# A change to a kernel

A Trainium2 kernel in Tile for eight cores. Each change is traced through the code before it is run; then its result is given, and at the end why.

## The inputs

From the reference program:

~~~python
D_MODEL = 2048
BATCH = 1
SEQ = 256
DEPTH = 2
BLOCK_Q = 128
RMS_EPS = 1e-6
ROPE_THETA = 10000.0
MASK_VALUE = -1e30
DA_HEADS = 8
DA_QK_DIM = 128
DA_V_DIM = 2 * DA_QK_DIM
DA_WIDTH = DA_HEADS * DA_V_DIM
LAMBDA_STD = 0.1
SB_HEADS = 16
SB_HEAD_DIM = 128
SB_WIDTH = SB_HEADS * SB_HEAD_DIM
SEGMENT_SIZES = (
    2 * DA_HEADS * DA_QK_DIM,
    2 * DA_HEADS * DA_QK_DIM,
    DA_WIDTH,
    DA_WIDTH,
    SB_WIDTH,
    SB_WIDTH,
    SB_WIDTH,
    SB_WIDTH,
    D_MODEL,
    D_MODEL,
)
IN_COLS = sum(SEGMENT_SIZES)
kernel_name = "hybrid_diffattn_stickbreaking_gated"
_drawn_inputs = setup_float32
def setup_float32(seed: int = 0) -> dict:
    key = jax.random.key(0)
    ks = jax.random.split(key, 13)
    f32 = jnp.float32
    x = jax.random.normal(ks[0], (BATCH, SEQ, D_MODEL), f32)
    norm_gain = 1.0 + 0.02 * jax.random.normal(ks[1], (DEPTH, D_MODEL), f32)
    w_in = jax.random.normal(ks[2], (DEPTH, D_MODEL, IN_COLS), f32) * D_MODEL ** -0.5
    qk_q_gain = 1.0 + 0.02 * jax.random.normal(ks[3], (DEPTH, DA_QK_DIM), f32)
    qk_k_gain = 1.0 + 0.02 * jax.random.normal(ks[4], (DEPTH, DA_QK_DIM), f32)
    lambda_q1 = LAMBDA_STD * jax.random.normal(ks[5], (DEPTH, DA_QK_DIM), f32)
    lambda_k1 = LAMBDA_STD * jax.random.normal(ks[6], (DEPTH, DA_QK_DIM), f32)
    lambda_q2 = LAMBDA_STD * jax.random.normal(ks[7], (DEPTH, DA_QK_DIM), f32)
    lambda_k2 = LAMBDA_STD * jax.random.normal(ks[8], (DEPTH, DA_QK_DIM), f32)
    subln_gain = 1.0 + 0.02 * jax.random.normal(ks[9], (DEPTH, DA_V_DIM), f32)
    w_branch_a = jax.random.normal(ks[10], (DEPTH, DA_WIDTH, D_MODEL), f32) * DA_WIDTH ** -0.5
    w_branch_b = jax.random.normal(ks[11], (DEPTH, SB_WIDTH, D_MODEL), f32) * SB_WIDTH ** -0.5
    w_out = jax.random.normal(ks[12], (DEPTH, D_MODEL, D_MODEL), f32) * D_MODEL ** -0.5
    return {"x": x, "norm_gain": norm_gain, "w_in": w_in,
            "qk_q_gain": qk_q_gain, "qk_k_gain": qk_k_gain,
            "lambda_q1": lambda_q1, "lambda_k1": lambda_k1,
            "lambda_q2": lambda_q2, "lambda_k2": lambda_k2,
            "subln_gain": subln_gain, "w_branch_a": w_branch_a,
            "w_branch_b": w_branch_b, "w_out": w_out}
def setup_float32(seed=0):
    import zlib
    import numpy as np
    out = dict(_drawn_inputs(seed))
    spreads = {}
    factors = {'norm_gain': 3.514,
     'qk_q_gain': 8.0,
     'qk_k_gain': 8.0,
     'lambda_k2': 7.793,
     'subln_gain': 8.0}
    for name, (base, spread) in spreads.items():
        noise = np.random.default_rng([zlib.crc32(name.encode()), seed]).standard_normal(out[name].shape)
        drawn = base * np.exp(spread * noise) if base else spread * noise
        out[name] = __import__('jax').numpy.asarray(drawn.astype(out[name].dtype))
    for name, factor in factors.items():
        out[name] = (out[name] * factor).astype(out[name].dtype)
    return out
def setup_inputs():
    return {k: jnp.asarray(v).astype(jnp.bfloat16) for k, v in setup_float32(0).items()}
~~~

## The kernel

This version passes the check below.

~~~python
import math
import ml_dtypes
import numpy as np
import concourse.bass as bass
from concourse import mybir
F32 = mybir.dt.float32
F32R = mybir.dt.float32r
F16 = mybir.dt.float16
BF = mybir.dt.bfloat16
I32 = mybir.dt.int32
AF = mybir.ActivationFunctionType
OP = mybir.AluOpType
AX = mybir.AxisListType
PE, ACT, DVE, POOL, SP = (
    mybir.EngineType.PE,
    mybir.EngineType.Activation,
    mybir.EngineType.DVE,
    mybir.EngineType.Pool,
    mybir.EngineType.SP,
)
EPS = 1e-6
NEG = -1e30
SCALE = 128**-0.5
def input_shard_spec():
    c = ("core_a", "core_b", "hbm")
    return {
        "w_branch_a": (None, None, c),
        "w_branch_b": (None, None, c),
        "w_out": (None, None, c),
    }
def _tables():
    d = 128
    inv = np.exp(-(np.arange(0, d, 2, dtype=np.float32) / d) * np.float32(math.log(10000.0))).astype(np.float32)
    ang = np.arange(256, dtype=np.float32)[:, None] * inv[None, :]
    cos, sin = np.cos(ang).astype(np.float32), np.sin(ang).astype(np.float32)
    t = np.stack([np.concatenate([cos, cos], 1), np.concatenate([-sin, sin], 1)], 1)
    return np.ascontiguousarray(t.reshape(2, 128, 2, 128).transpose(1, 0, 2, 3)).astype(np.float32)
def _consts():
    i = np.arange(128)
    ident = np.eye(128, dtype=np.float32)
    causal = np.where(i[None, :] <= i[:, None], 0.0, NEG).astype(np.float32)
    strict_t = np.where(i[:, None] < i[None, :], 0.0, NEG).astype(np.float32)
    tri = np.where(i[:, None] >= i[None, :], -1.0, 0.0).astype(np.float32)
    ones = -np.ones((128, 128), np.float32)
    f32 = np.ascontiguousarray(np.stack([ident, tri, ones], 1))
    bf = np.ascontiguousarray(np.stack([ident, causal, strict_t], 1)).astype(ml_dtypes.bfloat16)
    return f32, bf
def kernel(tc, ins, outs):
    nc = tc.nc
    pid = nc.sync.partition_id()
    cos_sin = nc.inline_tensor(_tables(), name="rope_tables")
    f32c, bfc = _consts()
    const_np = nc.inline_tensor(f32c, name="const_mats")
    const_bf = nc.inline_tensor(bfc, name="const_bf")
    nc.scalar.preload_act_table_set("natural_log_exp_and_others")
    from contextlib import ExitStack
    with ExitStack() as st:
        one = st.enter_context(tc.tile_pool(name="one", bufs=1))
        wp = st.enter_context(tc.tile_pool(name="wp", bufs=16))
        tp2 = st.enter_context(tc.tile_pool(name="tp2", bufs=6))
        w32p = st.enter_context(tc.tile_pool(name="w32p", bufs=4))
        wk = st.enter_context(tc.tile_pool(name="wk", bufs=1))
        wk2 = st.enter_context(tc.tile_pool(name="wk2", bufs=2))
        sm = st.enter_context(tc.tile_pool(name="sm", bufs=4))
        ps = st.enter_context(tc.tile_pool(name="ps", bufs=1, space=bass.MemoryType.PSUM))
        def ptile(tag, shape=(128, 512), dt=F32, bufs=2):
            return ps.tile(list(shape), dt, tag=tag, name=tag, bufs=bufs)
        hg16 = [one.tile([128, 8, 256], F16, name=f"hg16_{b}") for b in range(2)]
        hg32 = [one.tile([128, 8, 257], F32R, name=f"hg32_{b}") for b in range(2)]
        gua = [one.tile([128, 8, 256], F16, name=f"gua{b}") for b in range(2)]
        gub = [one.tile([128, 8, 256], F16, name=f"gub{b}") for b in range(2)]
        gy = [one.tile([128, 8, 256], F16, name=f"gy{b}") for b in range(2)]
        gx = [t[:].bitcast(BF) for t in gua]
        G = [list(range(8))]
        NS = 4 * 3 + 4 + 2 + 2
        shared = [t[:] for grp in (hg16, hg32, gua, gub, gy) for t in grp]
        cc = st.enter_context(tc.collective(replica_groups=G, shared_outs=shared, sems=NS))
        st.enter_context(tc.manual_schedule(engines={PE, SP, POOL}))
        sems = list(cc.sems)
        def bcast(dst, src):
            s = sems.pop(0)
            inc = cc.remote_dma_broadcast_einops(dst, src, remote_sem=s, repeat="R p f -> S p R f")
            cc.wait_inc(s, inc, acquire=[dst])
        xt = [wp.tile([128, 2048], BF, tag="w", name=f"xt{b}") for b in range(2)]
        cm = one.tile([128, 3, 128], F32, name="cm")
        bmat = one.tile([128, 3, 128], BF, name="bmat")
        grow = one.tile([32, 128], BF, name="grow")
        grow2 = one.tile([14, 128], BF, name="grow2")
        cs = one.tile([128, 2, 2, 128], F32, name="cs")
        xo_in = one.tile([128, 2, 256], BF, name="xo_in")
        gains = one.tile([128, 2, 256], BF, name="gains")
        nc.scalar.dma_start(grow[:], ins["norm_gain"].rearrange("l (k p) -> (l k) p", p=128))
        nc.scalar.dma_start(cm[:, 0, :], const_np[:, 0, :])
        for b in range(2):
            for hf in range(2):
                nc.sync.dma_start(
                    xt[b][:, hf * 1024 : (hf + 1) * 1024],
                    ins["x"][0, b * 128 : (b + 1) * 128, hf * 1024 : (hf + 1) * 1024],
                )
        def load_late():
            for i, name in enumerate(("qk_q_gain", "qk_k_gain")):
                nc.sync.dma_start(
                    gains[:, i, :], ins[name].rearrange("l c -> (l c)").unsqueeze(0).to_broadcast([128, 256])
                )
            nc.sync.dma_start(cs[:], cos_sin[:, :, :, :])
            nc.sync.dma_start(cm[:, 1:3, :], const_np[:, 1:3, :])
            nc.sync.dma_start(bmat[:], const_bf[:, :, :])
            nc.sync.dma_start(
                grow2[0:2, :], ins["norm_gain"][1, bass.ds(pid * 256, 256)].rearrange("(j p) -> j p", p=128)
            )
            nc.sync.dma_start(grow2[2:6, :], ins["subln_gain"].rearrange("l (j p) -> (l j) p", p=128))
            for i, name in enumerate(("lambda_q1", "lambda_q2", "lambda_k1", "lambda_k2")):
                nc.sync.dma_start(grow2[6 + 2 * i : 8 + 2 * i, :], ins[name][:, :])
            nc.sync.dma_start(
                xo_in[:], ins["x"][0][:, bass.ds(pid * 256, 256)].rearrange("(b p) n -> p b n", p=128)
            )
        def seg_load(l, a, b2, nm):
            tiles = []
            for i in range(4):
                t = wp.tile([128, 4, 512], BF, tag="w", name=f"w{nm}{l}_{i}")
                for j, s in enumerate((a, b2)):
                    nc.sync.dma_start(
                        t[:, :, j * 256 : (j + 1) * 256],
                        ins["w_in"][l][i * 512 : (i + 1) * 512, bass.ds(pid * 256 + s * 2048, 256)].rearrange(
                            "(k p) n -> p k n", p=128
                        ),
                    )
                tiles.append(t)
            return tiles
        SEG = dict(qk=(0, 1), sqk=(4, 5), v=(2, 6), z=(3, 7), g=(9, 8))
        W = [{}, {}]
        def load(l, nm):
            if nm in SEG:
                W[l][nm] = seg_load(l, *SEG[nm], nm)
                return
            W[l][nm] = []
            if nm == "ab":
                for i in range(4):
                    t = wp.tile([128, 2, 4, 256], BF, tag="w", name=f"wab{l}_{i}")
                    for j, n2 in enumerate(("w_branch_b", "w_branch_a")):
                        nc.sync.dma_start(
                            t[:, j], ins[n2][l][i * 512 : (i + 1) * 512, :].rearrange("(k p) n -> p k n", p=128)
                        )
                    W[l][nm].append(t)
            else:
                for i in range(2):
                    t = wp.tile([128, 8, 256], BF, tag="w", name=f"wo{l}_{i}")
                    for j in range(2):
                        nc.sync.dma_start(
                            t[:, j * 4 : (j + 1) * 4],
                            ins["w_out"][l][i * 1024 + j * 512 : i * 1024 + (j + 1) * 512, :].rearrange(
                                "(k p) n -> p k n", p=128
                            ),
                        )
                    W[l][nm].append(t)
        def convert(l):
            W[l]["qk32"] = []
            for i in range(4):
                t = w32p.tile([128, 4, 512], F32R, tag="w32", name=f"w32_{l}_{i}")
                for k in range(4):
                    if k % 2:
                        nc.scalar.copy(t[:, k, :], W[l]["qk"][i][:, k, :])
                    else:
                        nc.vector.tensor_copy(t[:, k, :], W[l]["qk"][i][:, k, :])
                W[l]["qk32"].append(t)
        ident = cm[:, 0, :]
        id16 = one.tile([128, 128], F16, name="id16")
        idb, mcaus, mstrict = bmat[:, 0, :], bmat[:, 1, :], bmat[:, 2, :]
        tri, nones = cm[:, 1, :], cm[:, 2, :]
        mean256 = one.tile([128, 128], F32R, name="mean256")
        gT = one.tile([128, 16], F32, name="gT")
        g2T = one.tile([128, 14], F32, name="g2T")
        gown = g2T[:, 0:2]
        growf = one.tile([32, 128], F32, name="growf")
        grow2f = one.tile([14, 128], F32, name="grow2f")
        epst = one.tile([128, 1], F32, name="epst")
        nc.vector.memset(epst[:], EPS)
        xoT = [one.tile([128, 256], F32, name=f"xoT{b}") for b in range(2)]
        NR = {}
        rstd, rp, eprp, ss = {}, {}, {}, {}
        def prep(b):
            ss[b] = sm.tile([128, 2], F32, tag="ss0", name="ss0")
            junk = tp2.tile([128, 512], BF, tag="t2k", name="junk")
            nc.scalar.activation(junk[:], xt[b][:, 0:512], AF.Square, accum_out=ss[b][:, 0:1])
            v = sm.tile([128, 1], F32, tag="v0", name="v0")
            nc.vector.tensor_scalar(v[:], ss[b][:, 0:1], 1.0 / 512, EPS, OP.mult, OP.add)
            nc.scalar.activation(v[:], v[:], AF.Ln)
            rs = sm.tile([128, 1], F32, tag="rs0", name="rs0")
            nc.scalar.activation(rs[:], v[:], AF.Exp, scale=-0.5)
            r = one.tile([128, 1], F32, name=f"rp{b}")
            nc.vector.tensor_scalar(r[:].bitcast(I32), rs[:].bitcast(I32), 0x7F800000, None, OP.bitwise_and)
            rp[b] = r
            dg = wk2.tile([128, 128], BF, tag="diag", name="diag")
            nc.vector.tensor_scalar(dg[:], ident, r[:], None, OP.mult)
            if b == 0:
                nc.vector.tensor_copy(growf[:], grow[:])
                gps = ptile("ov", bufs=1)
                nc.tensor.transpose(gps[:, 0:32], growf[:], cm[0:32, 0, 0:32])
                nc.vector.tensor_copy(gT[:], gps[:, 0:16])
            for i in range(4):
                tp = ptile("tr")
                for k in range(4):
                    kk = i * 4 + k
                    nc.tensor.matmul(
                        tp[:, k * 128 : (k + 1) * 128], xt[b][:, kk * 128 : (kk + 1) * 128], dg[:],
                        start=True, stop=True,
                    )
                nc.vector.tensor_tensor(
                    hg32[b][:, 2 * i : 2 * i + 2, 0:256].rearrange("p r (j t) -> p r j t", j=2),
                    tp[:].rearrange("p (r j t) -> p r j t", r=2, j=2),
                    gT[:, i * 4 : i * 4 + 4].rearrange("p (r j) -> p r j", r=2).unsqueeze(3)
                    .to_broadcast([128, 2, 2, 128]), OP.mult,
                )
        def prep16(b):
            for i in range(4):
                nc.scalar.copy(hg16[b][:, 2 * i : 2 * i + 2, :], hg32[b][:, 2 * i : 2 * i + 2, 0:256].bitcast(F32))
        def exact(b):
            r = rp[b]
            nc.scalar.activation(junkl[:, 0:1536], xt[b][:, 512:2048], AF.Square, accum_out=ss[b][:, 1:2])
            e = one.tile([128, 1], F32, name=f"eprp{b}")
            nc.vector.tensor_scalar(e[:], r[:], r[:], EPS, OP.mult, OP.mult)
            eprp[b] = e
            sv = sm.tile([128, 1], F32, tag="sv", name="sv")
            nc.vector.tensor_tensor(sv[:], ss[b][:, 0:1], ss[b][:, 1:2], OP.add)
            nc.vector.tensor_scalar(sv[:], sv[:], r[:], r[:], OP.mult, OP.mult)
            nc.vector.tensor_scalar(sv[:], sv[:], 1.0 / 2048, e[:], OP.mult, OP.add)
            nc.scalar.activation(sv[:], sv[:], AF.Ln)
            rd = one.tile([128, 1], F32, name=f"rstd0_{b}")
            nc.scalar.activation(rd[:], sv[:], AF.Exp, scale=-0.5)
            rstd[0, b] = rd
        def rows(l, b):
            n = 2 if l == 0 else 1
            dg = wk2.tile([128, 2, 128], F32, tag="dgr", name="dgr", bufs=1)
            for i, c in enumerate((rstd[l, b], rp[b])[:n]):
                nc.vector.tensor_scalar(dg[:, i], ident, c[:], None, OP.mult)
            tp = ptile("tr")
            nc.tensor.matmul(tp[:, 0 : n * 128], nones, dg[:, 0:n], start=True, stop=True)
            NR[l, b] = one.tile([128, n, 128], F32, name=f"NR{l}{b}")
            nc.vector.tensor_copy(NR[l, b][:], tp[:, 0 : n * 128].rearrange("p (n t) -> p n t", n=n))
        def late_consts():
            nc.vector.tensor_copy(id16[:], ident)
            nc.vector.tensor_scalar(mean256[:], nones, -1.0 / 256, None, OP.mult)
            nc.vector.tensor_copy(grow2f[:], grow2[:])
            gps = ptile("ov", bufs=1)
            nc.tensor.transpose(gps[:, 0:14], grow2f[:], cm[0:14, 0, 0:14])
            nc.vector.tensor_copy(g2T[:], gps[:, 0:14])
            lp = sm.tile([128, 4], F32, tag="lp", name="lp", bufs=1)
            nc.vector.tensor_tensor(lp[:], g2T[:, 6:10], g2T[:, 10:14], OP.mult)
            nc.tensor.matmul(gps[:, 16:20], nones, lp[:], start=True, stop=True)
            le = sm.tile([128, 4], F32, tag="le", name="le", bufs=1)
            nc.scalar.activation(le[:], gps[:, 16:20], AF.Exp, scale=-1.0)
            for l in range(2):
                li = 0.8 - 0.6 * math.exp(-0.3 * l)
                nlam[l] = one.tile([128, 1], F32, name=f"nlam{l}")
                nc.vector.tensor_tensor(nlam[l][:], le[:, 2 + l : 3 + l], le[:, l : l + 1], OP.subtract)
                nc.vector.tensor_scalar(nlam[l][:], nlam[l][:], li, None, OP.subtract)
                nsg[l] = one.tile([128, 2], F32, name=f"nsg{l}")
                nc.vector.tensor_scalar(nsg[l][:], g2T[:, 2 + 2 * l : 4 + 2 * l], li - 1.0, None, OP.mult)
        def own_x():
            for b in range(2):
                tp = ptile("tr")
                for j in range(2):
                    nc.tensor.matmul(
                        tp[:, j * 128 : (j + 1) * 128], xo_in[:, b, j * 128 : (j + 1) * 128], idb, start=True, stop=True
                    )
                nc.vector.tensor_copy(xoT[b][:], tp[:, 0:256])
        CT, ST, nsg, nlam = {}, {}, {}, {}
        def tables(l):
            gf = sm.tile([128, 2, 128], F32, tag="gf", name="gf", bufs=1)
            nc.gpsimd.tensor_scalar(gf[:, 0], gains[:, 0, l * 128 : (l + 1) * 128], SCALE, None, OP.mult)
            nc.gpsimd.tensor_copy(gf[:, 1], gains[:, 1, l * 128 : (l + 1) * 128])
            for b in range(2):
                CT[l, b] = one.tile([128, 2, 128], F32, name=f"CT{l}{b}")
                ST[l, b] = one.tile([128, 2, 128], F32, name=f"ST{l}{b}")
                for i in range(2):
                    nc.gpsimd.tensor_tensor(CT[l, b][:, i, :], cs[:, b, 0, :], gf[:, i], OP.mult)
                    nc.gpsimd.tensor_tensor(ST[l, b][:, i, 0:64], cs[:, b, 1, 0:64], gf[:, i, 64:128], OP.mult)
                    nc.gpsimd.tensor_tensor(ST[l, b][:, i, 64:128], cs[:, b, 1, 64:128], gf[:, i, 0:64], OP.mult)
        def h16(b, k):
            return hg16[b][:, k // 2, (k % 2) * 128 : (k % 2) * 128 + 128]
        def h32(b, k):
            return hg32[b][:, k // 2, (k % 2) * 128 : (k % 2) * 128 + 128]
        def chunk(t, k):
            return t[:, k // 2, (k % 2) * 128 : (k % 2) * 128 + 128]
        def projT(b, wt):
            p = ptile("pj", bufs=3)
            for k in range(16):
                for g in range(4):
                    nc.tensor.matmul(
                        p[:, g * 128 : (g + 1) * 128], wt[k // 4][:, k % 4, g * 128 : (g + 1) * 128], h16(b, k),
                        start=(k == 0 and g == 0), stop=(k == 15 and g == 3), skip_group_check=True,
                    )
            return p
        KT, SKT, V = {}, {}, {}
        for l in range(2):
            KT[l] = wk.tile([128, 2, 256], F32, tag="KT", name="KT")
            SKT[l] = wk.tile([128, 2, 256], F16, tag="SKT", name="SKT")
            V[l] = wk.tile([128, 2, 512], F16, tag="V", name="V")
        class Blk:
            def __init__(s, l, b):
                s.l, s.b, s.nk = l, b, b + 1
                s.tok = slice(b * 128, (b + 1) * 128)
            def Q(s, *others):
                blks = (s,) + others
                for t in blks:
                    t.qp = ptile("pj", bufs=3)
                for i in range(4):
                    for t in blks:
                        for k in range(4 * i, 4 * i + 4):
                            nc.tensor.matmul(
                                t.qp[:], h32(t.b, k), W[s.l]["qk32"][i][:, k % 4, :], start=(k == 0), stop=(k == 15)
                            )
            def R(s):
                l, b = s.l, s.b
                sred = sm.tile([128, 1], F32, tag="sred", name="sred")
                nc.vector.tensor_reduce(
                    sred[:], hg32[b][:, :, 256:257].bitcast(F32).rearrange("p r o -> p (r o)"), AX.X, OP.add
                )
                nc.vector.tensor_scalar(sred[:], sred[:], -1.0 / 2048, eprp[b][:], OP.mult, OP.add)
                nc.scalar.activation(sred[:], sred[:], AF.Ln)
                rd = one.tile([128, 1], F32, name=f"rstd1_{b}")
                nc.scalar.activation(rd[:], sred[:], AF.Exp, scale=-0.5)
                rstd[l, b] = rd
                rows(l, b)
            def QP(s):
                l, b, p = s.l, s.b, s.qp
                r = rstd[l, b]
                r2 = sm.tile([128, 1], F32, tag="r2", name="r2")
                nc.vector.tensor_scalar(r2[:], r[:], r[:], 1.0 / 128, OP.mult, OP.mult)
                sqj = wk.tile([128, 128], F32, tag="sqj", name="sqj")
                ss4 = sm.tile([128, 4], F32, tag="ss4", name="ss4")
                for g in range(4):
                    nc.scalar.activation(
                        sqj[:], p[:, g * 128 : (g + 1) * 128], AF.Square, accum_out=ss4[:, g : g + 1]
                    )
                nc.vector.tensor_scalar(ss4[:], ss4[:], r2[:], EPS, OP.mult, OP.add)
                nc.scalar.activation(ss4[:], ss4[:], AF.Ln)
                r4 = sm.tile([128, 4], F32, tag="r4", name="r4")
                nc.scalar.activation(r4[:], ss4[:], AF.Exp, scale=-0.5)
                nc.vector.tensor_scalar(r4[:], r4[:], r[:], None, OP.mult)
                qn = tp2.tile([128, 4, 128], F32, tag="t2k", name="qn")
                nc.vector.tensor_tensor(
                    qn[:], p[:].rearrange("p (g d) -> p g d", g=4), r4[:].unsqueeze(2).to_broadcast([128, 4, 128]),
                    OP.mult,
                )
                ta = tp2.tile([128, 4, 128], F32, tag="t2k", name="ta")
                tb = tp2.tile([128, 4, 128], F32, tag="t2k", name="tb")
                def v4(t):
                    return t[:].rearrange("p (i m) d -> p i m d", i=2)
                ct, sn = CT[l, b], ST[l, b]
                nc.vector.tensor_tensor(
                    v4(ta), v4(qn), ct[:].unsqueeze(2).to_broadcast([128, 2, 2, 128]), OP.mult
                )
                for lo, ro in ((0, 64), (64, 0)):
                    nc.vector.tensor_tensor(
                        v4(tb)[:, :, :, lo : lo + 64], v4(qn)[:, :, :, ro : ro + 64],
                        sn[:, :, lo : lo + 64].unsqueeze(2).to_broadcast([128, 2, 2, 64]), OP.mult,
                    )
                nc.vector.tensor_tensor(ta[:], ta[:], tb[:], OP.add)
                s.qr = ta
            def QT(s):
                tp = ptile("tr")
                for g in range(4):
                    nc.tensor.transpose(tp[:, g * 128 : (g + 1) * 128], s.qr[:, g], ident)
                s.qT = wk2.tile([128, 2, 128], F32, tag="qT", name="qT")
                nc.vector.tensor_copy(s.qT[:], tp[:, 0:256].rearrange("p (m t) -> p m t", m=2))
                nc.scalar.copy(KT[s.l][:, :, s.tok], tp[:, 256:512].rearrange("p (m t) -> p m t", m=2))
            def DS(s):
                l, b, N, kT = s.l, s.b, s.nk * 128, KT[s.l]
                sc = ptile("sc")
                scv = sc[:, 0 : 2 * N].rearrange("p (m k) -> p m k", m=2)
                for m in range(2):
                    nc.tensor.matmul(scv[:, m, :], s.qT[:, m, :], kT[:, m, 0:N], start=(m == 0), stop=False,
                                     skip_group_check=True)
                    nc.tensor.matmul(scv[:, m, b * 128 : N], idb, mcaus, start=False, stop=(m == 1),
                                     skip_group_check=True)
                mx = sm.tile([128, 2], F32, tag="mx", name="mx")
                nc.vector.tensor_reduce(mx[:], scv, AX.X, OP.max, negate=True)
                pr = tp2.tile([128, 2, 256], F32, tag="t2k", name="pr")
                s2 = sm.tile([128, 2], F32, tag="s2", name="s2")
                for m in range(2):
                    nc.scalar.activation(
                        pr[:, m, 0:N], scv[:, m, :], AF.Exp, bias=mx[:, m : m + 1], accum_out=s2[:, m : m + 1]
                    )
                rc = sm.tile([128, 2], F32, tag="rc", name="rc")
                nc.vector.reciprocal(rc[:], s2[:])
                nc.vector.tensor_scalar(pr[:, 1, 0:N], pr[:, 1, 0:N], rc[:, 1:2], nlam[l][:], OP.mult, OP.mult)
                s.a16 = wk2.tile([128, 256], F16, tag="a16", name="a16")
                nc.vector.scalar_tensor_tensor(
                    s.a16[:, 0:N], pr[:, 0, 0:N], rc[:, 0:1], pr[:, 1, 0:N], OP.mult, OP.add
                )
            def AT(s):
                N = s.nk * 128
                tp = ptile("tr", (128, 512), F16)
                for kt in range(s.nk):
                    nc.tensor.transpose(tp[:, kt * 128 : (kt + 1) * 128], s.a16[:, kt * 128 : (kt + 1) * 128], id16[:])
                s.aT = wk2.tile([128, 256], F16, tag="aT", name="aT")
                nc.vector.tensor_copy(s.aT[:, 0:N], tp[:, 0:N])
            def K(s):
                s.kp = projT(s.b, W[s.l]["sqk"])
            def KP(s):
                p = s.kp
                nr = NR[s.l, s.b][:, 0:1, :].to_broadcast([128, 2, 128])
                s.sqT = wk2.tile([128, 2, 128], F16, tag="sqT", name="sqT")
                nc.vector.scalar_tensor_tensor(
                    s.sqT[:], p[:, 0:256].rearrange("p (m t) -> p m t", m=2), -SCALE, nr, OP.mult, OP.mult
                )
                nc.vector.scalar_tensor_tensor(
                    SKT[s.l][:, :, s.tok], p[:, 256:512].rearrange("p (m t) -> p m t", m=2), -1.0, nr, OP.mult, OP.mult
                )
            def SS(s):
                b, nk, N, skT = s.b, s.nk, s.nk * 128, SKT[s.l]
                s.sc = sc = ptile("sc")
                scv = sc[:, 0 : 2 * N].rearrange("p (h k q) -> p h k q", h=2, k=nk)
                for h in range(2):
                    for kt in range(nk):
                        diag = kt == b
                        nc.tensor.matmul(
                            scv[:, h, kt], skT[:, h, kt * 128 : (kt + 1) * 128], s.sqT[:, h, :],
                            start=(h == 0 and kt == 0), stop=False, skip_group_check=True,
                        )
                        if diag:
                            nc.tensor.matmul(scv[:, h, kt], idb, mstrict, start=False, stop=(h == 1),
                                             skip_group_check=True)
                zc = tp2.tile([128, 512], F32, tag="t2k", name="zc")
                nc.vector.tensor_scalar(zc[:, 0 : 2 * N], sc[:, 0 : 2 * N], 40.0, None, OP.min)
                nc.scalar.activation(zc[:, 0 : 2 * N], zc[:, 0 : 2 * N], AF.Exp)
                nc.scalar.activation(zc[:, 0 : 2 * N], zc[:, 0 : 2 * N], AF.Ln, bias=1.0)
                s.spt = tp2.tile([128, 512], F32, tag="t2k", name="spt")
                nc.vector.tensor_tensor(s.spt[:, 0 : 2 * N], zc[:, 0 : 2 * N], sc[:, 0 : 2 * N], OP.max)
            def SC(s):
                nk, N, sc = s.nk, s.nk * 128, s.sc
                scv = sc[:, 0 : 2 * N].rearrange("p (h k q) -> p h k q", h=2, k=nk)
                spv = s.spt[:, 0 : 2 * N].rearrange("p (h k q) -> p h k q", h=2, k=nk)
                for h in range(2):
                    for kt in range(nk):
                        nc.tensor.matmul(scv[:, h, kt], tri, spv[:, h, kt], start=False, stop=False,
                                         skip_group_check=True)
                        if kt == 0 and nk == 2:
                            nc.tensor.matmul(scv[:, h, 0], nones, spv[:, h, 1], start=False, stop=False,
                                             skip_group_check=True)
                s.wT = wk.tile([128, 512], F16, tag="wT", name="wT")
                nc.scalar.activation(s.wT[:, 0 : 2 * N], sc[:, 0 : 2 * N], AF.Exp)
            def Vp(s):
                p = ptile("pj", bufs=3)
                for k in range(16):
                    nc.tensor.matmul(p[:], h16(s.b, k), W[s.l]["v"][k // 4][:, k % 4, :], start=(k == 0),
                                     stop=(k == 15))
                nc.scalar.activation(V[s.l][:, s.b, :], p[:], AF.Copy, scale=rstd[s.l, s.b][:])
            def OUT(s):
                nk, vv = s.nk, V[s.l]
                wv = s.wT[:, 0 : 2 * nk * 128].rearrange("p (h k q) -> p h k q", h=2, k=nk)
                s.ov = ov = ptile("ov", bufs=1)
                for h in range(2):
                    for kt in range(nk):
                        nc.tensor.matmul(
                            ov[:, 256 + h * 128 : 384 + h * 128], vv[:, kt, 256 + h * 128 : 384 + h * 128],
                            wv[:, h, kt], start=(kt == 0), stop=(kt == nk - 1),
                        )
                for j in range(2):
                    for kt in range(nk):
                        nc.tensor.matmul(
                            ov[:, j * 128 : (j + 1) * 128], vv[:, kt, j * 128 : (j + 1) * 128],
                            s.aT[:, kt * 128 : (kt + 1) * 128], start=(kt == 0), stop=(kt == nk - 1),
                        )
                s.oj = wk.tile([128, 256], F32R, tag="oj", name="oj")
                nc.scalar.activation(s.oj[:], ov[:, 0:256], AF.Square)
            def RO(s):
                tp = ptile("tr")
                for j in range(2):
                    nc.tensor.matmul(tp[:, 0:128], mean256[:], s.oj[:, j * 128 : (j + 1) * 128], start=(j == 0),
                                     stop=(j == 1))
                ro = wk.tile([128, 128], F32, tag="ro", name="ro")
                nc.scalar.activation(ro[:], tp[:, 0:128], AF.Ln, bias=epst[:])
                nc.scalar.activation(ro[:], ro[:], AF.Exp, scale=-0.5)
                s.on = wk.tile([128, 2, 128], F32, tag="on", name="on")
                nc.vector.tensor_tensor(
                    s.on[:], s.ov[:, 0:256].rearrange("p (j t) -> p j t", j=2),
                    ro[:].unsqueeze(1).to_broadcast([128, 2, 128]), OP.mult,
                )
            def sig(s, p, out):
                z = tp2.tile([128, 512], F32, tag="t2k", name="z")
                nc.vector.tensor_tensor(
                    z[:].rearrange("p (g t) -> p g t", g=4), p[:].rearrange("p (g t) -> p g t", g=4),
                    NR[s.l, s.b][:, 0:1, :].to_broadcast([128, 4, 128]), OP.mult,
                )
                nc.vector.tensor_scalar(out[:], z[:], 40.0, None, OP.min)
                nc.scalar.activation(out[:], out[:], AF.Exp)
                nc.scalar.activation(out[:], out[:], AF.Ln, bias=1.0)
                nc.scalar.activation(out[:], out[:], AF.Exp, scale=-1.0)
                return z
            def Z(s):
                p = projT(s.b, W[s.l]["z"])
                nz = tp2.tile([128, 512], F32, tag="t2k", name="nz")
                z = s.sig(p, nz)
                s.sz = wk.tile([128, 512], F32, tag="sz", name="sz")
                nc.vector.scalar_tensor_tensor(
                    s.sz[:, 256:512], z[:, 256:512], -1.0, nz[:, 256:512], OP.mult, OP.mult
                )
                for j in range(2):
                    nc.vector.scalar_tensor_tensor(
                        s.sz[:, j * 128 : (j + 1) * 128], z[:, j * 128 : (j + 1) * 128], nsg[s.l][:, j : j + 1],
                        nz[:, j * 128 : (j + 1) * 128], OP.mult, OP.mult,
                    )
            def U(s):
                b = s.b
                pay = wk.tile([128, 256], F16, tag="payb", name="payb")
                nc.vector.tensor_tensor(pay[:], s.ov[:, 256:512], s.sz[:, 256:512], OP.mult)
                bcast(gub[b][:], pay[:])
                pay = wk.tile([128, 256], F16, tag="paya", name="paya")
                nc.vector.tensor_tensor(pay[:], s.on[:].rearrange("p j t -> p (j t)"), s.sz[:, 0:256], OP.mult)
                bcast(gua[b][:], pay[:])
            def Gt(s):
                p = projT(s.b, W[s.l]["g"])
                s.gg = wk.tile([128, 512], F32, tag="gg", name="gg")
                s.sig(p, s.gg)
            def B(s):
                b, wt = s.b, W[s.l]["ab"]
                p = ptile("pj", bufs=3)
                for i, src in enumerate((gub, gua)):
                    for k in range(16):
                        for j in range(2):
                            nc.tensor.matmul(
                                p[:, i * 256 + j * 128 : i * 256 + (j + 1) * 128],
                                wt[k // 4][:, i, k % 4, j * 128 : (j + 1) * 128], chunk(src[b], k),
                                start=(i == 0 and k == 0 and j == 0), stop=(i == 1 and k == 15 and j == 1),
                                skip_group_check=True,
                            )
                yt = tp2.tile([128, 512], F32, tag="t2k", name="yt")
                nc.vector.tensor_tensor(yt[:], p[:], s.gg[:], OP.mult)
                pay = wk2.tile([128, 256], F16, tag="payy", name="payy")
                nc.vector.tensor_tensor(pay[:], yt[:, 0:256], yt[:, 256:512], OP.add)
                bcast(gy[b][:], pay[:])
            def Bh(s, j):
                b, wt = s.b, W[s.l]["ab"]
                p = ptile("pj", bufs=3)
                for i, src in enumerate((gub, gua)):
                    for k in range(16):
                        nc.tensor.matmul(
                            p[:, i * 128 : (i + 1) * 128], wt[k // 4][:, i, k % 4, j * 128 : (j + 1) * 128],
                            chunk(src[b], k), start=(k == 0), stop=(k == 15),
                        )
                yt = tp2.tile([128, 2, 128], F32, tag="t2k", name="yt")
                nc.vector.tensor_tensor(
                    yt[:], p[:, 0:256].rearrange("p (i t) -> p i t", i=2),
                    s.gg[:].rearrange("p (i j t) -> p i j t", i=2, j=2)[:, :, j], OP.mult,
                )
                pay = wk2.tile([128, 128], F16, tag="payh", name="payh")
                nc.vector.tensor_tensor(pay[:], yt[:, 0], yt[:, 1], OP.add)
                bcast(gy[b][:, :, j * 128 : (j + 1) * 128], pay[:])
            def O(s):
                b, wt = s.b, W[s.l]["o"]
                p = ptile("pj", bufs=3)
                for k in range(16):
                    for j in range(2):
                        nc.tensor.matmul(
                            p[:, j * 128 : (j + 1) * 128], wt[k // 8][:, k % 8, j * 128 : (j + 1) * 128],
                            chunk(gy[b], k), start=(k == 0 and j == 0), stop=(k == 15 and j == 1),
                            skip_group_check=True,
                        )
                nc.vector.tensor_tensor(xoT[b][:], p[:, 0:256], xoT[b][:], OP.add)
                xs = wk.tile([128, 2, 128], F32, tag="xs", name="xs")
                nc.vector.scalar_tensor_tensor(
                    xs[:], xoT[b][:].rearrange("p (j t) -> p j t", j=2), -1.0,
                    NR[0, b][:, 1:2, :].to_broadcast([128, 2, 128]), OP.mult, OP.mult,
                )
                pay = wk.tile([128, 256], F16, tag="payx", name="payx")
                s.pay32 = wk.tile([128, 257], F32R, tag="payx32", name="payx32")
                for j in range(2):
                    nc.scalar.activation(pay[:, j * 128 : (j + 1) * 128], xs[:, j], AF.Copy, scale=gown[:, j : j + 1])
                    nc.vector.tensor_scalar(
                        s.pay32[:, j * 128 : (j + 1) * 128], xs[:, j], gown[:, j : j + 1], None, OP.mult
                    )
                bcast(hg16[b][:], pay[:])
                s.xq = wk.tile([128, 2, 128], F32, tag="xq", name="xq")
                nc.scalar.activation(s.xq[:], xs[:], AF.Square)
            def OS(s):
                tp = ptile("tr")
                for j in range(2):
                    nc.tensor.matmul(tp[:, 0:1], s.xq[:, j], nones[:, 0:1], start=(j == 0), stop=(j == 1))
                nc.vector.tensor_copy(s.pay32[:, 256:257].bitcast(F32), tp[:, 0:1])
                bcast(hg32[s.b][:], s.pay32[:])
            def F(s, halves):
                b, wt = s.b, W[s.l]["o"]
                n = 256 // halves
                ps_ = [ptile("pj", bufs=3) for _ in range(halves)]
                for j in range(2):
                    hf = j * halves // 2
                    nc.tensor.matmul(
                        ps_[hf][:, j * 128 - hf * n : (j + 1) * 128 - hf * n], xoT[b][:, j * 128 : (j + 1) * 128], ident,
                        start=(j == 0 or halves == 2), stop=False, skip_group_check=True,
                    )
                order = list(range(0, 16, 2)) + list(range(1, 16, 2))
                for hf, p in enumerate(ps_):
                    for k in order:
                        nc.tensor.matmul(
                            p[:, 0:n], chunk(gy[b], k), wt[k // 8][:, k % 8, hf * n : (hf + 1) * n],
                            start=False, stop=(k == 15), skip_group_check=True,
                        )
                    xf = wk2.tile([128, 256], BF, tag="xf", name="xf")
                    nc.vector.tensor_copy(xf[:, 0:n], p[:, 0:n])
                    bcast(gx[b][:, :, hf * n : (hf + 1) * n], xf[:, 0:n])
                nc.sync.dma_start(
                    outs[0][0, b * 128 : (b + 1) * 128, :].rearrange("p (r f) -> p r f", r=8), gx[b]
                )
        a0, a1, c0, c1 = Blk(0, 0), Blk(0, 1), Blk(1, 0), Blk(1, 1)
        load(0, "qk")
        junkl = wp.tile([128, 2048], BF, tag="w", name="junkl")
        load_late()
        prep(0)
        prep(1)
        convert(0)
        prep16(0)
        exact(0)
        exact(1)
        for nm in ("sqk", "v", "z", "g", "ab", "o"):
            load(0, nm)
        tables(0)
        a0.Q(a1)
        prep16(1)
        a0.QP()
        a0.K()
        late_consts()
        rows(0, 0)
        rows(0, 1)
        a0.KP()
        a1.QP()
        a1.K()
        own_x()
        a1.KP()
        tables(1)
        a0.QT(); a0.SS()
        a0.Vp()
        a1.QT(); a0.DS(); a0.SC(); a1.SS()
        a1.Vp()
        a1.DS(); a0.AT(); a0.OUT(); a1.SC()
        a0.Z()
        a0.RO(); a0.U(); a1.AT()
        a1.Z()
        a1.OUT()
        a0.Gt()
        a1.RO(); a1.U()
        for nm in ("sqk", "qk", "v", "z", "g", "ab", "o"):
            load(1, nm)
        a0.B()
        a1.Gt()
        a0.O()
        convert(1)
        a1.B()
        a0.OS()
        c0.K()
        c0.R()
        a1.O()
        c0.KP()
        c0.Q()
        a1.OS()
        c0.QP(); c0.SS()
        c0.Vp()
        c0.SC(); c0.QT()
        c1.K()
        c1.R(); c1.KP()
        c0.DS(); c1.SS()
        c1.Vp()
        c0.AT(); c0.OUT(); c1.SC()
        c1.Q()
        c0.RO(); c1.QP()
        c0.Z()
        c0.U()
        c1.QT()
        c1.DS()
        c1.Z()
        c1.AT(); c1.OUT()
        c0.Gt()
        c1.RO(); c1.U()
        c0.B()
        c1.Gt()
        c1.Bh(0)
        c1.Bh(1)
        c0.F(1)
        c1.F(2)
~~~

## The check

Each version is built for the chip and then run in the instruction-level simulator with its race detector on. The run must end, and the outputs must be finite and agree with the reference within bounds. A version can fail by a data race, a semaphore race, a deadlock, NaN or inf, wrong values, a read of memory that it has not written, or a refusal by the build. The simulator fills memory that was never written with NaN and refuses most reads of bytes that still belong to an earlier tile. Tile gives a tile its slot at its first write; tiles of one tag take their slots in the order in which the code first writes them, while other ready work may be reordered; a deadlock over slots is found when the kernel is built.

## Change 1, to the kernel above

~~~diff
--- before.py
+++ after.py
@@ -47,7 +47,6 @@
     return f32, bf
 def kernel(tc, ins, outs):
     nc = tc.nc
-    pid = nc.sync.partition_id()
     cos_sin = nc.inline_tensor(_tables(), name="rope_tables")
     f32c, bfc = _consts()
     const_np = nc.inline_tensor(f32c, name="const_mats")
@@ -92,11 +91,9 @@
         nc.scalar.dma_start(grow[:], ins["norm_gain"].rearrange("l (k p) -> (l k) p", p=128))
         nc.scalar.dma_start(cm[:, 0, :], const_np[:, 0, :])
         for b in range(2):
-            for hf in range(2):
-                nc.sync.dma_start(
-                    xt[b][:, hf * 1024 : (hf + 1) * 1024],
-                    ins["x"][0, b * 128 : (b + 1) * 128, hf * 1024 : (hf + 1) * 1024],
-                )
+            for lo, hi in ((0, 256), (256, 1024), (1024, 2048)):
+                nc.sync.dma_start(xt[b][:, lo:hi], ins["x"][0, b * 128 : (b + 1) * 128, lo:hi])
+        pid = nc.sync.partition_id()
         def load_late():
             for i, name in enumerate(("qk_q_gain", "qk_k_gain")):
                 nc.sync.dma_start(
@@ -153,16 +150,28 @@
                             ),
                         )
                     W[l][nm].append(t)
-        def convert(l):
-            W[l]["qk32"] = []
+        def convert0():
+            W[0]["qk32"] = []
             for i in range(4):
-                t = w32p.tile([128, 4, 512], F32R, tag="w32", name=f"w32_{l}_{i}")
+                t = w32p.tile([128, 4, 512], F32R, tag="w32", name=f"w32_0_{i}")
+                w = W[0]["qk"][i]
+                nc.vector.tensor_copy(t[:, 0, :], w[:, 0, :])
+                nc.gpsimd.tensor_copy(t[:, 3, :], w[:, 3, :])
+                for k in (1, 2):
+                    nc.scalar.copy(t[:, k, :], w[:, k, :])
+                W[0]["qk32"].append(t)
+        def convert1(*idx):
+            gate = sm.tile([128, 1], F32, tag="gate", name="gate")
+            nc.gpsimd.memset(gate[:], 1.0)
+            for i in idx:
+                t = w32p.tile([128, 4, 512], F32R, tag="w32", name=f"w32_1_{i}")
+                w = W[1]["qk"][i]
                 for k in range(4):
                     if k % 2:
-                        nc.scalar.copy(t[:, k, :], W[l]["qk"][i][:, k, :])
+                        nc.scalar.activation(t[:, k, :], w[:, k, :], AF.Copy, scale=gate[:])
                     else:
-                        nc.vector.tensor_copy(t[:, k, :], W[l]["qk"][i][:, k, :])
-                W[l]["qk32"].append(t)
+                        nc.vector.tensor_scalar(t[:, k, :], w[:, k, :], gate[:], None, OP.mult)
+                W[1].setdefault("qk32", []).append(t)
         ident = cm[:, 0, :]
         id16 = one.tile([128, 128], F16, name="id16")
         idb, mcaus, mstrict = bmat[:, 0, :], bmat[:, 1, :], bmat[:, 2, :]
@@ -177,13 +186,13 @@
         nc.vector.memset(epst[:], EPS)
         xoT = [one.tile([128, 256], F32, name=f"xoT{b}") for b in range(2)]
         NR = {}
-        rstd, rp, eprp, ss = {}, {}, {}, {}
+        rstd, rp, eprp, ss, diag = {}, {}, {}, {}, {}
         def prep(b):
             ss[b] = sm.tile([128, 2], F32, tag="ss0", name="ss0")
-            junk = tp2.tile([128, 512], BF, tag="t2k", name="junk")
-            nc.scalar.activation(junk[:], xt[b][:, 0:512], AF.Square, accum_out=ss[b][:, 0:1])
+            junk = tp2.tile([128, 256], BF, tag="t2k", name="junk")
+            nc.scalar.activation(junk[:, 0:256], xt[b][:, 0:256], AF.Square, accum_out=ss[b][:, 0:1])
             v = sm.tile([128, 1], F32, tag="v0", name="v0")
-            nc.vector.tensor_scalar(v[:], ss[b][:, 0:1], 1.0 / 512, EPS, OP.mult, OP.add)
+            nc.vector.tensor_scalar(v[:], ss[b][:, 0:1], 1.0 / 256, EPS, OP.mult, OP.add)
             nc.scalar.activation(v[:], v[:], AF.Ln)
             rs = sm.tile([128, 1], F32, tag="rs0", name="rs0")
             nc.scalar.activation(rs[:], v[:], AF.Exp, scale=-0.5)
@@ -197,12 +206,14 @@
                 gps = ptile("ov", bufs=1)
                 nc.tensor.transpose(gps[:, 0:32], growf[:], cm[0:32, 0, 0:32])
                 nc.vector.tensor_copy(gT[:], gps[:, 0:16])
-            for i in range(4):
+            diag[b] = dg
+        def flip(b, *idx):
+            for i in idx:
                 tp = ptile("tr")
                 for k in range(4):
                     kk = i * 4 + k
                     nc.tensor.matmul(
-                        tp[:, k * 128 : (k + 1) * 128], xt[b][:, kk * 128 : (kk + 1) * 128], dg[:],
+                        tp[:, k * 128 : (k + 1) * 128], xt[b][:, kk * 128 : (kk + 1) * 128], diag[b][:],
                         start=True, stop=True,
                     )
                 nc.vector.tensor_tensor(
@@ -216,7 +227,7 @@
                 nc.scalar.copy(hg16[b][:, 2 * i : 2 * i + 2, :], hg32[b][:, 2 * i : 2 * i + 2, 0:256].bitcast(F32))
         def exact(b):
             r = rp[b]
-            nc.scalar.activation(junkl[:, 0:1536], xt[b][:, 512:2048], AF.Square, accum_out=ss[b][:, 1:2])
+            nc.scalar.activation(junkl[:, 0:1792], xt[b][:, 256:2048], AF.Square, accum_out=ss[b][:, 1:2])
             e = one.tile([128, 1], F32, name=f"eprp{b}")
             nc.vector.tensor_scalar(e[:], r[:], r[:], EPS, OP.mult, OP.mult)
             eprp[b] = e
@@ -230,7 +241,7 @@
             rstd[0, b] = rd
         def rows(l, b):
             n = 2 if l == 0 else 1
-            dg = wk2.tile([128, 2, 128], F32, tag="dgr", name="dgr", bufs=1)
+            dg = wk2.tile([128, 2, 128], F32, tag="dgr", name="dgr")
             for i, c in enumerate((rstd[l, b], rp[b])[:n]):
                 nc.vector.tensor_scalar(dg[:, i], ident, c[:], None, OP.mult)
             tp = ptile("tr")
@@ -300,12 +311,14 @@
             def __init__(s, l, b):
                 s.l, s.b, s.nk = l, b, b + 1
                 s.tok = slice(b * 128, (b + 1) * 128)
-            def Q(s, *others):
+            def Q(s, *others, pre=None):
                 blks = (s,) + others
                 for t in blks:
                     t.qp = ptile("pj", bufs=3)
                 for i in range(4):
                     for t in blks:
+                        if pre:
+                            pre(i, t.b)
                         for k in range(4 * i, 4 * i + 4):
                             nc.tensor.matmul(
                                 t.qp[:], h32(t.b, k), W[s.l]["qk32"][i][:, k % 4, :], start=(k == 0), stop=(k == 15)
@@ -514,10 +527,12 @@
                 p = projT(s.b, W[s.l]["g"])
                 s.gg = wk.tile([128, 512], F32, tag="gg", name="gg")
                 s.sig(p, s.gg)
-            def B(s):
+            def B(s, mid=None):
                 b, wt = s.b, W[s.l]["ab"]
                 p = ptile("pj", bufs=3)
                 for i, src in enumerate((gub, gua)):
+                    if i == 1 and mid:
+                        mid()
                     for k in range(16):
                         for j in range(2):
                             nc.tensor.matmul(
@@ -528,7 +543,7 @@
                             )
                 yt = tp2.tile([128, 512], F32, tag="t2k", name="yt")
                 nc.vector.tensor_tensor(yt[:], p[:], s.gg[:], OP.mult)
-                pay = wk2.tile([128, 256], F16, tag="payy", name="payy")
+                pay = wk.tile([128, 256], F16, tag="payy", name="payy")
                 nc.vector.tensor_tensor(pay[:], yt[:, 0:256], yt[:, 256:512], OP.add)
                 bcast(gy[b][:], pay[:])
             def Bh(s, j):
@@ -608,34 +623,40 @@
         junkl = wp.tile([128, 2048], BF, tag="w", name="junkl")
         load_late()
         prep(0)
+        flip(0, 0, 1, 2, 3)
         prep(1)
-        convert(0)
-        prep16(0)
+        convert0()
         exact(0)
         exact(1)
+        def pre(i, b):
+            if (i, b) == (0, 0):
+                flip(1, 0, 1)
+            if (i, b) == (0, 1):
+                flip(1, 2, 3)
         for nm in ("sqk", "v", "z", "g", "ab", "o"):
             load(0, nm)
         tables(0)
-        a0.Q(a1)
+        a0.Q(a1, pre=pre)
+        prep16(0)
         prep16(1)
         a0.QP()
         a0.K()
-        late_consts()
         rows(0, 0)
         rows(0, 1)
         a0.KP()
         a1.QP()
         a1.K()
-        own_x()
         a1.KP()
         tables(1)
         a0.QT(); a0.SS()
+        late_consts()
         a0.Vp()
         a1.QT(); a0.DS(); a0.SC(); a1.SS()
         a1.Vp()
         a1.DS(); a0.AT(); a0.OUT(); a1.SC()
         a0.Z()
         a0.RO(); a0.U(); a1.AT()
+        own_x()
         a1.Z()
         a1.OUT()
         a0.Gt()
@@ -643,11 +664,11 @@
         for nm in ("sqk", "qk", "v", "z", "g", "ab", "o"):
             load(1, nm)
         a0.B()
+        convert1(0, 1)
         a1.Gt()
         a0.O()
-        convert(1)
-        a1.B()
-        a0.OS()
+        convert1(2, 3)
+        a1.B(a0.OS)
         c0.K()
         c0.R()
         a1.O()
@@ -666,13 +687,12 @@
         c0.RO(); c1.QP()
         c0.Z()
         c0.U()
-        c1.QT()
-        c1.DS()
+        c0.Gt()
+        c1.QT(); c1.DS()
         c1.Z()
         c1.AT(); c1.OUT()
-        c0.Gt()
+        c0.B()
         c1.RO(); c1.U()
-        c0.B()
         c1.Gt()
         c1.Bh(0)
         c1.Bh(1)
~~~

### Trace

1. The hunks, in order.
 - `pid` is now read after the x loads.
 - The x loads become three pieces per block.
 - `convert` splits into `convert0` (with POOL copies) and `convert1(*idx)` (with a `gate` tile in `sm`).
 - `prep` squares 256 columns; the flips move to `flip(b, *idx)`, with `diag[b]` kept.
 - `exact` covers the other 1792 columns.
 - `dgr` has 2 slots; `payy` goes from `wk2` to `wk`.
 - `Q` takes `pre`; `B` takes `mid`.
 - Reordered calls: `prep16(0)`, `late_consts`, `own_x`, `convert1(0, 1)`, `a0.OS`, `c0.Gt`, `c0.B`.

2. `pid`. Its uses are in `load_late` and `seg_load`, first called at `load(0, "qk")` and `load_late()`, after `pid = nc.sync.partition_id()`. The x loads do not use it. The name is bound in `kernel` before any closure runs.

3. x pieces. (0,256), (256,1024), (1024,2048) cover 2048 columns. `prep` reads 0:256, `exact` reads 256:2048 into `junkl[:, 0:1792]`, which lies within 2048. 256 + 1792 = 2048 and the divisor is `1.0 / 256`. The power of two `rp` may come from a rougher mean, but `sv` multiplies the full sum by r*r and `eprp` carries EPS*r*r, so the exact scale is restored. Float16 range is not strained, since r only normalises to about one.

4. `flip(1, ...)` inside `Q`. PE order: `pre(0,0)` gives flips 0 and 1 of block 1, then a0's k=0..3; `pre(0,1)` gives flips 2 and 3, then a1's k=0..3; later trips add none. Is any `hg32[1]` chunk read before its write? a1 at i=0 reads ranks 0 and 1, written by flip 0; at i=3 it reads ranks 6 and 7, written by flip 3. All flips precede. `diag` has two slots in `wk2` and two tiles, so block 0's is not replaced. The flips use "tr" banks while "pj" groups are open; `start=True` clears only its own bank (the Trainium skill's PSUM page), so the Q sums stand.

5. Weight slots. "w" has 16 slots: xt 0-1, qk 2-5, junkl 6, sqk 7-10, v 11-14, z 15-18, g 19-22, ab 23-26, o 27-28. Tile 17 can need xt1, whose last PE reader `flip(1)` is now written after `load(0, "z")`. Does that block? PE `flip(1)` needs xt1, diag and "tr", and its flips 2 and 3 stand behind a0's k=0..3, which need no later load either; `exact(1)` needs no later load. SP waits, PE and ACT go on, and SP resumes. The engines do not wait in a ring.

6. `convert0`. Plane 0 goes to DVE, 3 to POOL, 1 and 2 to ACT: all four are written. POOL reads and writes SBUF only. Every writer outputs F32R. POOL then goes to `tables(0)`, whose inputs come from SP loads issued before the slot waits.

7. `convert1`. `gate` is a [128,1] F32 of 1.0, so values are unchanged. The memset comes before its readers in the code. A pointer scale is legal on both engines. `qk32` is appended 0,1 then 2,3, as `Q` indexes it. `W[1]["qk"]` is set by `load(1)` above. By rotation, qk1 tiles are 33-36; 33 and 34 follow z tiles (free after `a1.Z`), 35 and 36 follow g0 and g1 (free after `a1.Gt`). PE does not need conversions before `c0.Q`, so POOL, held by a broadcast or not, closes no cycle. The w32 slots are free after the layer 0 `Q`.

8. Moved constants. `nlam`: first read in `a0.DS`; `id16`: `a0.AT`; `nsg`: `a0.Z`; `mean256`: `a0.RO`; `gown`: `a0.O`. All follow `late_consts()`. Its "ov" tile lies between `prep(0)` and `a0.OUT`, with its last reader `le` before OUT. `own_x` now comes before `a1.Z`, and `xoT` is first read in `a0.O`. `prep16(0)` precedes `a0.K`, the first reader of `hg16[0]`.

9. `a1.B(a0.OS)`. PE runs the 32 gub matmuls, then `OS` into a "tr" bank, then the gua ones with `start=False` in the "pj" bank. `OS` needs `xq` and `pay32` from `a0.O`, earlier in the code. Both broadcasts change place on every core alike, and `sems.pop(0)` follows code order. Count: U 8, B 3, Bh 2, O 2, OS 2, F 3 = 20 = `NS`. If POOL blocks on the OS arrivals, no core's OS depends on `a1.B`'s result, so all reach it.

10. Remote overwrites. Can another core's `OS` write land in `hg32[0]` while it is read here? That core needs this core's gy[0], sent after `a0.B`, after `a0.Gt` read all of `hg16[0]`, after `prep16(0)` read `hg32[0]`; `a0.Q` is earlier on PE. The Trainium skill's TensorE page says matmuls start and complete in program order. For `gy[0]` in layer 1: a remote `c0.B` needs this core's `c0.U`, which comes after `c0.K`, after `a0.O` read gy[0]. For gx[0], which is gua[0]: a remote `c0.F` needs this core's `c0.B` output. Each chain is closed.

11. Reordered tail. `c0.Gt` writes `gg` (one slot) after `a1.B` read the last one; `c0.B` reads it before `c1.Gt`. g1 tiles (45-48) follow sqk1, free after `c1.K`, and ab1 follows qk1, free after conversion. `t2k` has 6 slots: c1's ta is live through `c0.Z` (two tiles) and `c0.Gt` (one). Counting qn, ta, tb, two, one = 6, the seventh is `pr` in `c1.DS` after `c1.QT`, on qn's slot. ov, sz, oj and on keep c0 before c1. `c0.B` waits for c0.U only, sent earlier by every core, so `c1.RO` behind it is not part of a cycle.

12. `payy` with one slot: a1.B's write waits for a0.B's send, which depends on nothing later. The same shape holds for payb.

13. Space, in bytes per partition, tiles rounded to 32.
 - `one`: 49216 shared (hg16 8192, hg32 16448, gua/gub/gy 24576) plus about 22560 = 71776.
 - `wp` 65536, `tp2` 12288, `w32p` 32768.
 - `wk` with payy: 18464.
 - `wk2`: (256+1024+512+512+512+512+256+1024)*2 = 9216.
 - `sm`: 12 tags*4*32 + 64 + 1024 = 2624.
 - The sum is 212672 against 224 KiB less 16 KiB, about 208 KiB (the Trainium skill's SBUF page). It fits, narrowly. The growth is 512 for payy/dgr and 128 for gate; leaving payy in `wk2` would have gone over. Any hidden reserve of the collective is not printed.

14. No fault was found. The riskiest access is the read of `hg32[1]` by a1's trips in `Q`, closed by `flip(1, 0, 1)` and `flip(1, 2, 3)` standing ahead of them. The remaining risk is the narrow space total, which by the printed tiles still fits. The forecast is a pass.

Verdict before the run: it passes the check (chance of passing: 83 in 100).

### Result

The version passed the check.

## Why change 1 passed

A near version deadlocked:

~~~text
concourse.bass_interp.DeadlockException: Deadlock detected!
Tile wg0_2_308 (needed by I-309, InstDMACopy from kernel.py::119) is waiting for a slot of tag 'w' of pool 'wp' (bufs=16); all of that tag's slots are held by wg0_0_302, wg0_1_305, wsqk0_0_266, wsqk0_1_269, wsqk0_2_272, wsqk0_3_275, wv0_0_278, wv0_1_281, wv0_2_284, wv0_3_287, wz0_0_290, wz0_1_293, wz0_2_296, wz0_3_299, xt0_134, xt1_135.
If the tiles on a line above must be live at the same time, raise bufs= for their tag or give some of them another tag.
Core 0, ins I-310, InstDMACopy from kernel.py::119 deadlocked waiting for instruction I-309, InstDMACopy from kernel.py::119 to start in instruction I-310
[cut]
~~~

From that version to this one:

~~~diff
--- before.py
+++ after.py
@@ -627,4 +627,6 @@
         prep(1)
         convert0()
+        exact(0)
+        exact(1)
         def pre(i, b):
             if (i, b) == (0, 0):
@@ -637,6 +639,4 @@
         a0.Q(a1, pre=pre)
         prep16(0)
-        exact(0)
-        exact(1)
         prep16(1)
         a0.QP()
~~~

A tile takes its slot at its first write, and tiles of one tag are first written in code order. This rule, given with the check, decides the case.

`junkl` is tag "w" and is first written by `exact(0)`. Here `exact(0)` and `exact(1)` stand before the loop `for nm in ("sqk", "v", "z", "g", "ab", "o")`. So `junkl` is the seventh tile, behind two xt and four qk, and gets one of the 16 slots at once. The squares end without any later load, `flip(1, ...)` is then the last reader of `xt[1]`, and both xt slots come free.

The near version called both after `a0.Q(a1, pre=pre)` and `prep16(0)`. There `junkl` stood behind every layer 0 load. Its message lists 16 holders: xt0, xt1, four sqk, four v, four z, wg0_0 and wg0_1. The qk tiles were already released and `junkl` held nothing. `wg0_2` needed a slot. The xt tiles still had `exact` to read them, `exact` had to write `junkl`, and that first write came after those of wg0_2, ab and o. The sqk, v, z and g tiles feed projections written after `a0.Q`. `a0.K` alone frees nothing, because `a1.K` reads the sqk tiles too; `a1.K` and every v, z and g projection stand on PE behind `rows(0, 0)`, whose matmul needs `rstd[0, 0]` from `exact(0)`. None could release a slot.

On a chip. No chip run of this version is shown, and a pass in the simulator leaves that open.

The trace in hindsight. The forecast was right. Step 5 decided it: it numbers `junkl` 6, before sqk at 7 to 10, and notes that "`exact(1)` needs no later load". It did not say that the place of the `exact` calls gives `junkl` that number.

Step 7 is false in "By rotation", as is step 11's "g1 tiles (45-48) follow sqk1": slots come from the free pool. In the near version z2 is tile 16, yet z2, z3, wg0_0 and wg0_1 took the released qk slots while xt0 and xt1 were still held.

The 20 broadcasts and the 212672 bytes recount correctly. The pass settles the space doubt of steps 13 and 14 for the build.

To carry over. When a scratch tile shares a tag with queued weight loads, find the code position of its first write. If that write lies behind loads that need slots which only its own instruction can free, the build deadlocks.
